# A change to a kernel

A Trainium2 kernel in raw Bass. Each change is traced through the code before it is run; then its result is given, and at the end why.

## The inputs

From the reference program:

~~~python
D_MODEL = 1024
BATCH = 1
SEQ = 256
DEPTH = 2
MIX_WIDTH = D_MODEL
MLA_HEADS = 8
MLA_V = (MIX_WIDTH // 2) // MLA_HEADS
MLA_NOPE = 64
MLA_ROPE = 32
MLA_Q_LORA = D_MODEL // 4
MLA_KV_LORA = D_MODEL // 8
FOX_HEADS = 8
FOX_HEAD_DIM = (MIX_WIDTH // 2) // FOX_HEADS
FOX_W = FOX_HEADS * FOX_HEAD_DIM
IN_SPLITS = (MLA_Q_LORA, MLA_KV_LORA, MLA_ROPE, FOX_W, FOX_W, FOX_W, FOX_HEADS)
IN_COLS = sum(IN_SPLITS)
Q_BLOCK = 128
ROPE_THETA = 10000.0
D_FF = D_MODEL * 7 // 2
N_EXPERTS = 8
TOP_K = 2
EPS = 1e-6
DEPTH_2 = 1
HEAD_DIM = 64
RWKV_HEADS = 8
RWKV_DIM = RWKV_HEADS * HEAD_DIM
LORA_W = 64
LORA_A = 64
LORA_G = 128
RWKV_COLS = 3 * RWKV_DIM + LORA_W + LORA_A + LORA_G
ATTN_PATTERNS = ((128, 1), (512, 4), (2048, 16))
ATTN_HEADS_PER_GROUP = 4
ATTN_HEADS = ATTN_HEADS_PER_GROUP * len(ATTN_PATTERNS)
ATTN_DIM = ATTN_HEADS * HEAD_DIM
ATTN_COLS = 3 * ATTN_DIM
ATTN_OUT_DIM = ATTN_HEADS_PER_GROUP * HEAD_DIM
ROT_DIM = HEAD_DIM // 4
ROPE_THETA_2 = 500000.0
def setup_inputs(seed=0):
    out = dict(first_inputs(seed))
    for name, value in second_inputs(seed + 1).items():
        if name != "x":
            out[name + "_2"] = value
    return out
def setup_inputs(seed=0):
    import zlib
    import numpy as np
    out = dict(_drawn_inputs(seed))
    spreads = {}
    factors = {'q_norm_g': 3.171,
     'norm1_g_2': 2.999,
     'a_gate0_2': 2.722,
     'gn_w_2': 25.458,
     'gn_b_2': 22.396,
     'q_norm_g_2': 6.99,
     'k_norm_g_2': 8.0,
     'b_merge_2': 6.474,
     'b_router_group_2': 33.715,
     'b_router_expert_2': 38.968,
     'norm2_g_2': 7.449}
    for name, (base, spread) in spreads.items():
        noise = np.random.default_rng([zlib.crc32(name.encode()), seed]).standard_normal(out[name].shape)
        drawn = base * np.exp(spread * noise) if base else spread * noise
        out[name] = jnp.asarray(drawn.astype(out[name].dtype))
    for name, factor in factors.items():
        out[name] = (out[name] * factor).astype(out[name].dtype)
    return out
~~~

## The kernel

This version passes the check below. Parts that the changes do not touch are left out, as marked.

~~~python
import itertools
from contextlib import ExitStack, nullcontext
import numpy as np
import concourse.bass as bass
from concourse import mybir
ALU = mybir.AluOpType
ACT = mybir.ActivationFunctionType
F32 = mybir.dt.float32
I32 = mybir.dt.int32
AX = mybir.AxisListType.X
P = 128
D = 1024
DT = D // P
T = 256
# ... lines 15 to 18 left out
HD = 64
# ... lines 20 to 31 left out
    at, out = 0, {}
# ... lines 33 to 39 left out
    at, out = 0, {}
# ... lines 41 to 58 left out
    def up(self, k=1):
        self.count += k
        return self.sem, k
    def at(self, n):
        return self.sem, n + self.base
# ... lines 64 to 78 left out
class Loads:
    def __init__(self, ring, n, slots=RING, turns=1, order=None):
        assert turns == 1 or n % slots == 0
        self.ring, self.n, self.slots, self.turns = ring, n, slots, turns
# ... lines 83 to 92 left out
        at = turn * self.n + (self.first + j)
# ... lines 94 to 109 left out
    def done(self, j, turn=0):
        return self.ring.used, turn * self.n + (self.first + j + 1)
class Pieces:
# ... lines 113 to 119 left out
        at = self.starts[j % len(self.starts)]
# ... lines 121 to 136 left out
    def head(self, sp):
        for j in range(RING):
            sp.wait_ge(*self.follows.done(j))
            self.load(sp, j)
    def ready(self, eng, j, turn=0):
        at = (self.turned + turn) * (16 * self.per) + 16 * (j // len(self.arrived) + 1)
        eng.wait_ge(self.arrived[j % len(self.arrived)], at)
        return self.place(j)
    def done(self, j, turn=0):
        return self.used, (self.turned + turn) * self.n + (j + 1)
# ... lines 147 to 165 left out
        self.ring = sb("ring", [P, RING, SLOT])
        self.weights = self.new_ring("slot", [self.ring[:, p, :] for p in range(RING)] + [None] * LATE)
        self.used = self.weights.used
        self.xT = sb("x_chan", [P, DT, T])
        self.hT = sb("h_chan", [P, DT, T])
# ... lines 171 to 173 left out
        self.amp = sb("amp", [P, 2, 2, DT])
        self.rstd = sb("rstd", [P, 4, T])
        self.bank = [ctx.enter_context(nc.psum_tensor(f"bank{i}", [P, 512], F32)) for i in range(8)]
# ... lines 177 to 206 left out
    def v(self, name, i=None):
        s = VEC[name]
        if i is None:
            return self.vec[:, s]
        return self.vec[:, s.start + i:s.start + i + 1]
# ... lines 212 to 222 left out
def keep_warm(k, bank, n):
    ident = k.t("ident")
    for _ in range(n):
        k.nc.tensor.matmul(bank[:, 0:P], ident, ident, start=True, stop=True)
def dve_modulation(k, dve, loads, slots, l, c_row, product, link, first=0):
    for j in slots:
        w = loads.ready(dve, j)
        for i in range(2):
# ... lines 231 to 235 left out
            else:
                mul.then_inc(loads.ring.used, 1)
                dve.wait_ge(*loads.done(j))
# ... lines 239 to 246 left out
def stage_setup(k, loads, nxt, side):
# ... lines 248 to 253 left out
    with nc.Block() as block:
        @block.sync
        def _(sp):
# ... lines 257 to 261 left out
            sp.dma_start(k.xT[:, :, :], k.dram["xT"][:, :, :]).then_inc(*x_arrived.up(16))
# ... lines 263 to 293 left out
class Norms:
    def __init__(self, k, square, groups, bank, lead="ones", count=None):
        self.k, self.square, self.groups, self.bank = k, square, groups, bank
        self.sq_ready, self.sum_ready = k.counter("squares_ready"), k.counter("sums_ready")
        self.var_ready, self.root_ready = k.counter("var_ready"), k.counter("root_ready")
    def act_squares(self, act):
        at = 0
# ... lines 301 to 304 left out
        k, at = self.k, 0
# ... lines 306 to 312 left out
    def dve_var(self, dve, eps=EPS):
        k = self.k
        for g, (_, _, width) in enumerate(self.groups):
            dve.wait_ge(*self.sum_ready.at(g + 1))
            k.nc.vector.tensor_scalar(k.rstd[:, g, :], self.bank[g][:, 0:T],
                                      1.0 / width, eps, ALU.mult, ALU.add).then_inc(*k.counter("dve_step").up())
            dve.wait_ge(*k.counter("dve_step").last())
            k.nc.vector.reciprocal(k.rstd[:, g, :], k.rstd[:, g, :]).then_inc(*self.var_ready.up())
# ... lines 321 to 325 left out
class StreamNorm:
    def __init__(self, k, bank):
        self.k, self.bank = k, bank
# ... lines 329 to 331 left out
    def act_square(self, act, i, src, scale=1.0):
# ... lines 333 to 340 left out
    def act_own_square(self, act, i, src):
        if i >= 2:
            act.wait_ge(*self.squares_added.at(max(1, i - 2)))
        self.k.nc.scalar.activation(self.k.rstd[:, 1 + i % 2, :], src, ACT.Square).then_inc(*self.square_ready.up())
    def dve_add(self, dve, i):
# ... lines 346 to 348 left out
        rstd = self.k.rstd
        self.k.nc.vector.tensor_tensor(rstd[:, 3, :], rstd[:, 1 + i % 2, :], rstd[:, 1 if i == 1 else 3, :], ALU.add)\
            .then_inc(*self.squares_added.up())
    def pe_sum_last(self, pe):
        ones, rstd = self.k.t("ones"), self.k.rstd
# ... lines 354 to 364 left out
    def dve_scale(self, dst, amp, signal):
        for t in range(DT):
            self.k.nc.vector.scalar_tensor_tensor(dst[:, t, :], self.k.xT[:, t, :], amp[:, t:t + 1],
                                                  self.k.rstd[:, 0, :], ALU.mult, ALU.mult).then_inc(*signal.up())
# ... lines 369 to 373 left out
class TokenNorm(StreamNorm):
    def pe_sums(self, pe):
        rstd, last = self.k.rstd, 1 + (DT - 1) % 2
# ... lines 377 to 398 left out
def stage_mixer(k, l, loads, nxt, norm, nxt_norm, side=None):
    nc = k.nc
    S = k.counter
    dve_step, act_step = S("dve_step"), S("act_step")
    tile_done, tile_out = S("tile_done"), S("tile_out")
    with ExitStack() as ctx:
# ... lines 405 to 420 left out
        banks, lat_sums = k.bank[1:6], k.bank[0]
# ... lines 422 to 431 left out
        with nc.Block() as block:
            @block.sync
            def _(sp):
# ... lines 435 to 445 left out
                if side is not None:
                    for j in range(2 * side.slots, side.n):
                        side.load(sp, j)
                    for j in range(10, loads.n):
                        sp.wait_ge(*side.done(side.n - side.slots + j - 10))
# ... lines 451 to 461 left out
            def _(pe):
                def product(n):
# ... lines 464 to 466 left out
                    if n >= NB:
                        pe.wait_ge(*tile_out.at(n - NB + 1))
# ... lines 469 to 507 left out
            def _(act):
# ... lines 509 to 515 left out
                for n, (kind, j, i) in enumerate(items):
                    act.wait_ge(*item_done(n))
                    b = banks[n % NB]
                    if kind == "query":
                        a(qm[:, i, :], b[:, 0:T], ACT.Copy, scale=96 ** -0.5).then_inc(*tile_out.up())
                    elif kind == "key":
                        a(km[0:64, i, :], b[0:64, 0:T], ACT.Copy).then_inc(*tile_out.up())
                    elif kind == "value":
                        a(vm[:, i, :], b[:, :], ACT.Copy).then_inc(*tile_out.up())
                    elif j < 2:
                        if n < 3:
                            a(sq[:, n, :], b[:, 0:T], ACT.Square).then_inc(*lat_squares.up())
                        a((cq[:, 0, :], cq[:, 1, :], ckv[:, 0, :], misc[:, :])[n], b[:, 0:T], ACT.Copy)\
                            .then_inc(*tile_out.up())
                    elif j < 8:
                        dst, h0, scale = (qf, 2, HD ** -0.5) if j < 4 else (kf, 6, 1.0)
                        h = 2 * (2 * (j - h0) + i)
                        a(dst[0:64, h, :], b[0:64, 0:T], ACT.Copy, scale=scale)
                        a(dst[0:64, h + 1, :], b[64:128, 0:T], ACT.Copy, scale=scale).then_inc(*tile_out.up())
                    else:
                        half = j - 8
                        a(vf[:, i, half * T:half * T + T], b[:, 0:T], ACT.Copy).then_inc(*tile_out.up())
# ... lines 538 to 541 left out
                    if n == 5:
                        act.wait_ge(*lat_var.at(1))
                        a(k.rstd[:, 0:2, :], k.rstd[:, 0:2, :], ACT.Sqrt).then_inc(*lat_root.up())
                    if n == 7:
                        act.wait_ge(*forget_step.at(1))
                        a(e, e, ACT.Exp, scale=-1.0).then_inc(*act_step.up())
# ... lines 548 to 550 left out
            def _(dve):
# ... lines 552 to 565 left out
                dve.wait_ge(*tile_out.at(4))
# ... lines 567 to 573 left out
                v.reciprocal(k.rstd[:, 0:2, :], k.rstd[:, 0:2, :]).then_inc(*lat_var.up())
# ... lines 575 to 590 left out
                for i in range(5):
                    if i < 4:
                        dve.wait_ge(*tile_out.at(10 + 2 * i))
# ... lines 594 to 609 left out
        def gains(t):
# ... lines 611 to 617 left out
        with nc.Block() as block:
# ... lines 619 to 622 left out
            def _(pe):
                for n in range(DT):
                    if n % 2 == 0:
                        w = slot_tiles(loads.ready(pe, 10 + n // 2))
                    if n >= 4:
                        pe.wait_ge(*S("tile_out").at(n - 3))
# ... lines 629 to 641 left out
            def _(act):
                act.wait_ge(*S("var_ready").at(1))
                nc.scalar.activation(inverse, inverse, ACT.Sqrt).then_inc(*S("lat_root").up())
                for n in range(DT):
                    act.wait_ge(*S("x_out").at(n + 1))
                    nxt_norm.act_own_square(act, n, k.xT[:, n, :])
            @block.vector
            def _(dve):
                v = nc.vector
                link = linker(dve, dve_step)
# ... lines 652 to 655 left out
                for n in range(DT):
                    dve.wait_ge(*(S("tile_done").at(n // 2 + 1) if n % 2 == 0 else loads.done(10 + n // 2)))
                    part, share = parts[n % 2], k.mod[:, l, 16 + n:17 + n]
                    v.tensor_tensor(part, out_banks[n % 4], inverse, ALU.mult).then_inc(*S("tile_out").up())
                    dve.wait_ge(*S("tile_out").last())
                    link(v.scalar_tensor_tensor(k.xT[:, n, :], part[:, 0, :], share, k.xT[:, n, :], ALU.mult, ALU.add))
                    v.scalar_tensor_tensor(k.xT[:, n, :], part[:, 1, :], share, k.xT[:, n, :], ALU.mult, ALU.add)\
                        .then_inc(*S("x_out").up())
# ... lines 664 to 679 left out
def causal_attention(k, kinds, prob, pT, sums, gains, sq, oT):
    nc = k.nc
    S = k.counter
# ... lines 683 to 692 left out
    with nc.Block() as block:
        @block.tensor
        def _(pe):
# ... lines 696 to 732 left out
            for u in range(N):
                if u + 2 < N:
                    scores(u + 2)
                if u == N - 1:
                    keep_warm(k, k.bank[0], 5)
# ... lines 738 to 741 left out
            keep_warm(k, k.bank[0], 4)
        @block.scalar
        def _(act):
# ... lines 745 to 755 left out
            def turned_out(u):
# ... lines 757 to 760 left out
                for kb in range(qb + 1):
                    last = nc.scalar.activation(turned[u % 2][:, kb, :, :],
                                                k.bank[4 + kb][:, :].rearrange("p (h n) -> p h n", h=4), ACT.Copy)
# ... lines 764 to 781 left out
        def _(dve):
            v = nc.vector
            link = linker(dve, S("dve_step"))
# ... lines 785 to 799 left out
            def values_out(u):
# ... lines 801 to 803 left out
                for i in range(2):
                    last = v.tensor_scalar(oT[:, t0 + i, qb * P:(qb + 1) * P], k.bank[6 + u % 2][:, i * P:(i + 1) * P],
                                           gains(t0 + i), None, ALU.mult)
# ... lines 807 to 818 left out
def stage_dense(k, l, loads, nxt, norm, nxt_norm):
    nc = k.nc
    S = k.counter
# ... lines 822 to 824 left out
    with ExitStack() as ctx:
# ... lines 826 to 836 left out
        with nc.Block() as block:
            @block.sync
            def _(sp):
# ... lines 840 to 845 left out
                for j in range(loads.slots, loads.n):
                    loads.load(sp, j)
                    done = j - loads.slots + 1
                    for i in range((done - 1) * 25 // 28, done * 25 // 28):
# ... lines 850 to 856 left out
            def _(act):
                norm.act_root(act)
                norm.act_shift(act, k.hT, k.mod[:, l, 24:32])
                act.wait_ge(*S("small_arrived").at(16))
                nc.scalar.activation(c_row[:, :], c_row[:, :], ACT.Silu).then_inc(*S("act_step").up())
                for c in range(FFN_CHUNKS):
                    act.wait_ge(*loads.done(where["gate", c]))
# ... lines 864 to 867 left out
                nc.scalar.activation(k.rstd[:, 0, 0:1], k.t("eps"), ACT.Sqrt)
                for t in range(DT):
                    act.wait_ge(*S("x_out").at(t + 1))
                    nxt_norm.act_own_square(act, t, k.xT[:, t, :])
            @block.tensor
            def _(pe):
                keep_warm(k, k.bank[7], 8)
                for j, (kind, c) in enumerate(pairs):
# ... lines 876 to 896 left out
                    for f in range(2):
                        for t in range(DT):
                            if j == 0 and f == 0:
                                pe.wait_ge(*S("h_ready").at(t + 1))
                            mm = nc.tensor.matmul(b[:, f * T:(f + 1) * T], w[:, t, f * P:(f + 1) * P], k.hT[:, t, :],
                                                  start=(t == 0), stop=(t == DT - 1))
                    mm.then_inc(k.used, 1)
                keep_warm(k, k.bank[6], 6)
                nxt_norm.pe_sum_last(pe)
                keep_warm(k, k.bank[6], 4)
            @block.vector
            def _(dve):
                link = linker(dve, S("dve_step"))
                norm.dve_inverse(dve, link)
                norm.dve_scale(k.hT, k.amp[:, l, 1, :], norm.scaled)
                for c in range(FFN_CHUNKS):
                    dve.wait_ge(*loads.done(where["up", c]))
                    dve.wait_ge(*silu_done.at(c + 1))
                    if c >= 2:
                        dve.wait_ge(*loads.done(where["down", c - 2]))
# ... lines 917 to 929 left out
                for t in range(DT):
                    dve.wait_ge(*(S("tile_done").at(t // 2 + 1) if t < DT - 2 else loads.done(len(pairs) - 1)))
                    nc.vector.scalar_tensor_tensor(k.xT[:, t, :], k.bank[t // 2][:, (t % 2) * T:(t % 2) * T + T],
                                                   k.mod[:, l, 40 + t:41 + t], k.xT[:, t, :], ALU.mult, ALU.add)\
                        .then_inc(*S("x_out").up())
# ... lines 935 to 937 left out
def stage_route(k, m, norm_gain, shift, norm, loads=None):
    nc = k.nc
    S = k.counter
    E, W, R = m.experts, m.width, m.router_cols
    dve_step, pe_step, act_step = S("dve_step"), S("pe_step"), S("act_step")
# ... lines 943 to 945 left out
    logit_rows = k.rstd[0:R, 1, :]
# ... lines 947 to 949 left out
    with nc.Block() as block:
# ... lines 951 to 956 left out
        def _(act):
            norm.act_root(act)
            if shift is not None:
                norm.act_shift(act, k.hT, shift)
            for n in range(4):
                tok, q = n // 2, n % 2
                act.wait_ge(*S("turn_done").at(n + 1))
                nc.scalar.activation(m.h_tok[:, tok, q * 512:(q + 1) * 512], turn_banks[n][:, :], ACT.Copy)
# ... lines 965 to 970 left out
        def _(pe):
            pe.wait_ge(*S("router_arrived").at(0))
            keep_warm(k, k.bank[7], 8)
            for t in range(DT):
                pe.wait_ge(*S("h_ready").at(t + 1))
                mm = nc.tensor.matmul(k.bank[4][0:R, 0:T], router_w[:, t, :], k.hT[:, t, :], start=(t == 0),
                                      stop=(t == DT - 1))
            mm.then_inc(*S("logits_done").up())
            for n in range(4):
# ... lines 980 to 986 left out
                for i in range(4):
                    mm = nc.tensor.transpose(turn_banks[n][:, i * P:(i + 1) * P],
                                             k.hT[:, 4 * q + i, tok * P:(tok + 1) * P], k.t("ident"))
                mm.then_inc(*S("turn_done").up())
            keep_warm(k, k.bank[5], 10)
# ... lines 992 to 998 left out
            keep_warm(k, k.bank[5], 8)
        @block.vector
        def _(dve):
            link = linker(dve, dve_step)
            v = nc.vector
            norm.dve_inverse(dve, link)
            norm.dve_scale(k.hT, norm_gain, S("h_ready") if shift is None else norm.scaled)
# ... lines 1006 to 1017 left out
                link(v.tensor_reduce(col("at"), idx, AX, ALU.min))
                link(v.tensor_tensor(hot, iota[:, :, 0:n], col("at").broadcast_to([P, TT, n]), ALU.is_equal))
                if rest is not None:
                    link(v.scalar_tensor_tensor(rest, hot, 2 * NEG, src, ALU.mult, ALU.add))
            if m.grouped:
# ... lines 1023 to 1028 left out
                v.tensor_tensor(gl, gl, col("m0").broadcast_to([P, TT, G]), ALU.subtract).then_inc(*dve_step.up())
# ... lines 1030 to 1043 left out
                v.tensor_scalar(col("at"), col("m1"), 0.0, None, ALU.mult).then_inc(*S("logit_step").up())
# ... lines 1045 to 1056 left out
    iota, idx, at = spread(k.t("iota")[:, 0:n], TT), small["idx"][:, :, 0:n], small["at"][:, :, :]
# ... lines 1058 to 1065 left out
class TokenRoute:
    def __init__(self, k, m, norm):
        S = k.counter
# ... lines 1069 to 1074 left out
        self.rows = k.rstd[0:m.router_cols, 1, :]
        self.logits = k.bank[1][:, T:T + TT * m.router_cols]
    def act(self, act):
# ... lines 1078 to 1080 left out
        for n in range(4):
            tok, q = n // 2, n % 2
            act.wait_ge(*self.tok_turned.at(n + 1))
            self.k.nc.scalar.activation(m.h_tok[:, tok, q * 512:(q + 1) * 512], self.turn_banks[n][:, :], ACT.Copy,
                                        scale=m.inverse[:, tok:tok + 1]).then_inc(*self.tok_ready.up())
# ... lines 1086 to 1089 left out
    def pe(self, pe):
# ... lines 1091 to 1097 left out
        for n in range(4):
            tok, q = n // 2, n % 2
            for i in range(4):
                mm = nc.tensor.transpose(self.turn_banks[n][:, i * P:(i + 1) * P],
                                         k.xT[:, 4 * q + i, tok * P:(tok + 1) * P], k.t("ident"))
            mm.then_inc(*self.tok_turned.up())
        keep_warm(k, k.bank[5], 10)
# ... lines 1105 to 1147 left out
        v.tensor_scalar(col["at"], col["m1"], 0.0, None, ALU.mult).then_inc(*self.logit_step.up())
# ... lines 1149 to 1172 left out
def pick_slots(k, m, experts, link):
    W, n = m.width, experts.stop - experts.start
    for t in range(TT):
        own = m.pick[:, t, experts.start * W:experts.stop * W].rearrange("p (e w) -> p e w", e=n)
        last = k.nc.vector.tensor_tensor(own, spread(k.t("iota")[:, 1:W + 1], n), spread_last(m.place[:, t, experts], W),
# ... lines 1178 to 1195 left out
def gate_turns(k, m, pe, t, banks):
    B, batches = m.block, m.experts * m.width // m.block // 4
    pe.wait_ge(*k.counter("mask_ready").at(t + 1))
    for b in range(batches):
        n = t * batches + b
        if n >= len(banks):
            pe.wait_ge(*k.counter("turn_out").at(n - len(banks) + 1))
        for i in range(4):
            mm = k.nc.tensor.transpose(banks[n % len(banks)][0:B, i * P:(i + 1) * P],
                                       m.gated[t][:, (4 * b + i) * B:(4 * b + i + 1) * B], k.t("ident"))
        mm.then_inc(*k.counter("turn_done").up())
def gate_out(k, m, act, t, banks):
    B, batches = m.block, m.experts * m.width // m.block // 4
    for b in range(batches):
        n = t * batches + b
        act.wait_ge(*k.counter("turn_done").at(n + 1))
        k.nc.scalar.activation(m.gate_t[0:B, 4 * b:4 * b + 4, t * P:(t + 1) * P],
                               banks[n % len(banks)][0:B, :].rearrange("p (g n) -> p g n", g=4), ACT.Copy)\
# ... lines 1214 to 1234 left out
class BlockWork:
    def __init__(self, k, m, loads, looped):
        S = k.counter
# ... lines 1238 to 1243 left out
        bank = k.bank
# ... lines 1245 to 1272 left out
    def pe_project(self, pe, g, first, banks, width, depth=range(DT)):
        for t in depth:
            w = self.loads.ready(pe, first + t, g).rearrange("p (i n) -> p i n", i=QUADS)
            for r in range(self.blocks):
                for i in range(QUADS):
                    mm = self.k.nc.tensor.matmul(banks[r][i * TILE:(i + 1) * TILE, 0:width],
# ... lines 1279 to 1325 left out
    def act_expert(self, act, g, gates):
        k, m = self.k, self.m
        for c in range(2):
            act.wait_ge(*self.loads.done(7 + 16 * c, g))
# ... lines 1330 to 1333 left out
            if gates and c == 0:
                act.wait_ge(*k.counter("turn_done").at(1))
                k.nc.scalar.activation(m.gate_t[0:m.width, m.experts - 1, :], self.gate_banks[0][0:m.width, 0:T],
                                       ACT.Copy).then_inc(*k.counter("turn_out").up())
# ... lines 1338 to 1382 left out
    def dve_add_mixed(self, dve, gate):
        k = self.k
        for t, q in itertools.product(range(TT), range(2)):
            dve.wait_ge(*k.counter("rows_turned").at(2 * t + q + 1))
            for i in range(4):
                own = k.xT[:, 4 * q + i, t * P:(t + 1) * P]
                last = k.nc.vector.scalar_tensor_tensor(own, self.gate_banks[q][:, i * P:(i + 1) * P],
# ... lines 1390 to 1396 left out
    def act_sums_out(self, act, g, y_ready):
        if not self.looped and g > 0:
            act.wait_ge(*self.k.counter("sums_stored").at(16 * g))
        act.wait_ge(*self.loads.done(45, g))
        for r, q in itertools.product(range(self.blocks), (2, 3)):
            last = self.k.nc.scalar.activation(self.m.y[r * TILE:(r + 1) * TILE, q * T:(q + 1) * T],
                                               self.sum_bank[r][q * TILE:(q + 1) * TILE, :], ACT.Copy)
        last.then_inc(*y_ready.up())
    def dve_sums_out(self, dve, g, y_ready):
        if not self.looped and g > 0:
            dve.wait_ge(*self.k.counter("sums_stored").at(16 * g))
        dve.wait_ge(*self.loads.done(45, g))
# ... lines 1409 to 1439 left out
    def dve_expert(self, dve, g, last, between=None):
        v, m = self.k.nc.vector, self.m
        for c in range(2):
            if c and between is not None:
                between()
            dve.wait_ge(*self.loads.done(15 + 16 * c, g))
# ... lines 1446 to 1462 left out
    at, over, n = small["l"][:, :, :], small["l2"][:, :, :], small["idx"][:, :, :]
# ... lines 1464 to 1473 left out
def stage_blocks(k, m, loads, head, again, family, residual_gate, nxt_norm):
    nc = k.nc
    S = k.counter
# ... lines 1477 to 1496 left out
    with nc.Block() as block:
        @block.sync
        def _(sp):
# ... lines 1500 to 1505 left out
            with sp.If(fullest > W):
                sp.wait_ge(*loads.done(45, G - 1))
# ... lines 1508 to 1515 left out
        def _(pool):
            pool.wait_ge(*S("rows_placed").at(1))
            for t in range(TT):
                for r in range(2):
                    nc.gpsimd.indirect_dma_start(k.dram["rows"][:, :], bass.IndirectOffsetOnAxis(
# ... lines 1521 to 1526 stand in the diff
                main.pe_gather(pe, 0, half)
            fullest = pe.value_load(m.fullest_int[0:1, 0:1], min_val=0, max_val=T)
            for g in range(G):
                main.pe_expert(pe, g, g == 0, g + 1 == G)
            with pe.If(fullest > W):
# ... lines 1532 to 1550 left out
                for i in range(2):
                    mm = nc.tensor.matmul(tail_bank[q][:, i * T:(i + 1) * T], m.y[:, (2 * q + i) * P:(2 * q + i + 1) * P],
                                          m.gate_t[0:W, G - 1, :], start=True, stop=True)
                mm.then_inc(*main.spread_done.up())
            for t in range(DT):
                pe.wait_ge(*final_ready.at(t + 1))
# ... lines 1557 to 1563 stand in the diff
                main.act_expert(act, g, g == 0)
                if g + 1 < G:
                    main.act_sums_out(act, g, main.y_ready)
                    main.act_store_sums(act, g)
            nc.scalar.activation(k.rstd[:, 0, 0:1], k.t("eps"), ACT.Sqrt)
            fullest = act.value_load(m.fullest_int[0:1, 0:1], min_val=0, max_val=T)
# ... lines 1570 to 1581 left out
            for t in range(DT):
                act.wait_ge(*S("x_out").at(t + 1))
                nxt_norm.act_own_square(act, t, k.xT[:, t, :])
                if t >= 3:
                    act.wait_ge(*final_used.at(t - 2))
                nc.scalar.activation(final_sq[t % 3], k.xT[:, t, :], ACT.Square, scale=k.v("final_g", t))\
                    .then_inc(*final_ready.up())
        @block.vector
        def _(dve):
            v = nc.vector
            link = linker(dve, S("dve_step"))
# ... lines 1593 to 1601 left out
            def add_gated(link):
                for t in range(DT):
                    link(v.scalar_tensor_tensor(k.xT[:, t, :], m.acc[:, t, :], residual_gate[:, t:t + 1],
                                                k.xT[:, t, :], ALU.mult, ALU.add))
# ... lines 1606 to 1614 left out
            more_link = linker(dve, k.counter("dve_step"))
# ... lines 1616 to 1646 left out
            for t in range(DT):
                dve.wait_ge(*main.spread_done.at(t // 2 + 1))
                v.scalar_tensor_tensor(k.xT[:, t, :], tail_bank[t // 2][:, (t % 2) * T:(t % 2 + 1) * T],
                                       residual_gate[:, t:t + 1], k.xT[:, t, :], ALU.mult, ALU.add)\
                    .then_inc(*S("x_out").up())
# ... lines 1652 to 1658 left out
class LaneWork:
    def __init__(self, k, m, loads, looped):
        S = k.counter
# ... lines 1662 to 1670 left out
        bank = k.bank
# ... lines 1672 to 1674 left out
    def at(self, j, g):
        return (j, g) if self.looped else (g * self.per_group + j, 0)
# ... lines 1677 to 1700 left out
    def act_turned(self, act, g):
        act.wait_ge(*self.turn_done.at(g + 1))
        self.k.nc.scalar.activation(self.m.gate_t[:, :], self.turn_bank[:, 0:T], ACT.Copy)\
# ... lines 1704 to 1765 left out
    def act_group(self, act, g):
        act.wait_ge(*self.loads.done(*self.at(self.per_proj - 1, g)))
# ... lines 1768 to 1777 left out
    def dve_group(self, dve, g, last=False):
# ... lines 1779 to 1783 left out
        dve.wait_ge(*self.loads.done(*self.at(self.up_end - 1, g)))
# ... lines 1785 to 1793 left out
    def dve_sum_out(self, dve, g, half):
        dve.wait_ge(*self.loads.done(*self.at(self.up_end + (half + 1) * self.per_half - 1, g)))
        self.k.nc.vector.tensor_copy(self.m.y[:, half * 512:(half + 1) * 512], self.k.bank[half][:, :])\
            .then_inc(*self.y_ready.up())
    def dve_collect(self, dve, g, quarters):
        xT = self.k.xT
        for q in quarters:
            dve.wait_ge(*self.spread_done.at(g * 4 + (q + 1)))
            self.k.nc.vector.tensor_tensor(xT[:, 2 * q:2 * q + 2, :],
                                           self.spread_bank[q % 2][:, :].rearrange("p (t n) -> p t n", t=2),
                                           xT[:, 2 * q:2 * q + 2, :], ALU.add).then_inc(*self.acc_done.up())
def stage_lanes(k, m, loads, again, family, out, route):
    nc = k.nc
    S = k.counter
# ... lines 1808 to 1824 left out
    def write_out(sp, q):
        sp.dma_start(out[:, 2 * q:2 * q + 2, :], k.xT[:, 2 * q:2 * q + 2, :]).then_inc(*S("out").up(16))
    with nc.Block() as block:
        @block.sync
        def _(sp):
# ... lines 1830 to 1834 left out
            with sp.If(fullest > W):
                sp.wait_ge(*loads.done(loads.n - 1))
# ... lines 1837 to 1874 left out
        def _(dve):
            v = nc.vector
            link = linker(dve, S("dve_step"))
# ... lines 1878 to 1895 left out
            more_link = linker(dve, k.counter("dve_step"))
# ... lines 1897 to 1912 left out
class Mixture:
    def __init__(self, k, ctx, name, experts, width, router_name, router_cols, grouped, h_tok=None):
# ... lines 1915 to 1937 left out
        else:
# ... lines 1939 to 1946 left out
            self.chosen_sums = [x[:, :, :].rearrange("p t n -> p (t n)").rearrange("p (t n) -> p t n", t=TT)
                                for x in (k.hT, self.acc)]
            self.silu, self.hidden = sb("silu", [P, blocks, WIDE]), sb("hidden", [P, blocks, WIDE])
            self.turned = sb("turned", [P, blocks, WIDE + NARROW])
            spare = k.hT[:, :, :].rearrange("p t n -> p (t n)")
            own = [spare[:, t * E * width:(t + 1) * E * width] for t in range(2048 // (E * width))]
            self.gated = own[0:TT] if len(own) > 1 else own * TT
def stage_wide_mixture(k, m, gain, shift, loads, nxt, residual_gate, norm, nxt_norm):
    nc = k.nc
    stage_route(k, m, gain, shift, norm)
    def head(sp):
        for j in range(nxt.slots):
            sp.wait_ge(*loads.done(32 + j, m.experts - 1))
            nxt.load(sp, j)
    family = m.name + "_more_"
    ring = k.new_ring(family + "slot", [k.ring[:, p, :] for p in range(RING - 2, RING)])
# ... lines 1963 to 1969 left out
    ring = k.new_ring(family + "slot", [k.ring[:, p, :] for p in range(3)])
    again = []
    for r in range(1, -(-T // m.width)):
        ring.skipped = loads.first + loads.skipped - ring.ordered
# ... lines 1974 to 1980 left out
def stage_hybrid(k, loads, nxt, nxt_norm):
    nc = k.nc
    with ExitStack() as ctx:
        def sb(name, shape, dt=F32):
            return ctx.enter_context(nc.sbuf_tensor(f"hyb_{name}", shape, dt))
        mixed = k.late_mixed.rearrange("p (n t) -> p n t", n=14)
# ... lines 1987 to 1991 left out
        acc = k.hT
# ... lines 1993 to 1999 left out
        rec = Recurrence(k, mixed, g, tab2, flat, whole, v_back)
        hybrid_front(k, loads, rec, gate, qk, v_tok, dilated, tab2, trig)
        hybrid_attention(k, qk, v_tok, dilated, lent, o, fin)
        rec.scan(loads)
        hybrid_merge(k, loads, nxt, rec, o, fin, gate, acc, nxt_norm)
U_TILES = (12, 13, 4, 5, 6, 7, 0, 1, 2, 3, 8, 9, 10, 11)
# ... lines 2006 to 2011 stand in the diff
    mixed, g, v_back = rec.mixed, rec.g, rec.v_back
    r, kx, v_ = mixed[:, 0:4, :], mixed[:, 4:8, :], mixed[:, 8:12, :]
    at, bt, rt, kt = rec.at, rec.bt, rec.rt, rec.kt
    lw, ag, L = (k.ring[:, 5 + i, :].rearrange("p (n t) -> p n t", n=8) for i in range(3))
    sq = k.ring[:, 5:7, :].rearrange("p s n -> p (s n)")[:, 0:3072].rearrange("p (t n) -> p t n", t=12)
    lora = k.ring[:, 12, :]
    kd = k.ring[:, 12, :].rearrange("p (n t) -> p n t", n=8)
    kk = k.ring[:, 13, 0:1024].rearrange("p (n t) -> p n t", n=4)
    tmp = k.ring[:, 13, 1024:2048].rearrange("p (n t) -> p n t", n=4)
    raw = k.ring[:, 9, 0:4 * (T + 2)].rearrange("p (i n) -> p i n", i=4)
# ... lines 2022 to 2028 stand in the diff
    NB = len(banks)
    decay_bank, gate_bank = k.bank[5], k.bank[6]
    pair_banks = [b[:, :].rearrange("p (t n) -> p t n", t=2) for b in (k.bank[7], k.bank[0], k.bank[5], k.bank[6])]
    c = float(np.exp(-0.5))
    tile_done, tile_out, mixed_ready = S("tile_done"), S("tile_out"), S("mixed_ready")
    lora_done, lora_out, inputs_ready = S("lora_done"), S("lora_out"), S("inputs_ready")
    g_done, g_out = S("g_done"), S("g_out")
    keys_ready, key_squares, key_sums, key_roots = S("keys_ready"), S("key_squares"), S("key_sums"), S("key_roots")
    log_ready, exp_done, prepared = S("log_ready"), S("exp_done"), S("prepared")
# ... lines 2038 to 2040 left out
    def done(n):
        return tile_done.at(n // 2 + 1) if n % 2 == 0 else loads.done(n // 2)
# ... lines 2043 to 2048 left out
    with nc.Block() as block:
# ... lines 2050 to 2059 left out
        def _(pe):
            def lora_product(i):
# ... lines 2062 to 2064 left out
                nc.tensor.matmul(decay_bank[:, 0:T], lora[0:64, cols], mixed[0:64, 12, :], start=True, stop=True)
                nc.tensor.matmul(gate_bank[:, 0:T], lora[64:128, cols], mixed[64:128, 12, :], start=True,
                                 stop=True).then_inc(*lora_done.up())
            def g_products():
                pe.wait_ge(*S("lora_arrived").at(16))
                pe.wait_ge(*inputs_ready.at(2))
                for i in range(4):
                    mm = nc.tensor.matmul(pair_banks[i // 2][:, i % 2, :], lora[:, 1024 + i * P:1024 + (i + 1) * P],
                                          mixed[:, 13, :], start=True, stop=True)
# ... lines 2074 to 2089 left out
                    pe.wait_ge(*(key_roots.at(1) if j < 2 else bonus_out.at(1) if j < 4 else root_ready.at(j - 3)))
                    nc.tensor.matmul(pair_banks[j % 4], k.t("heads2"), sq[:, pair(j), :], start=True, stop=True)\
                        .then_inc(*sums_ready.up())
            def rot_products(js):
                for j in js:
                    pe.wait_ge(*scaled.at(j + 1))
# ... lines 2096 to 2102 stand in the diff
                b = banks[n % NB]
# ... lines 2104 to 2113 stand in the diff
                mm.then_inc(*(tile_done.up() if n % 2 == 0 else (k.used, 1)))
                if n == 4:
                    g_products()
                if 4 <= n < 12:
                    lora_product(n - 4)
                if n == 10:
# ... lines 2120 to 2129 left out
                    rot_products(range(4, 6))
        @block.scalar
        def _(act):
            a = nc.scalar.activation
            act.wait_ge(*S("var_ready").at(1))
            a(inner, inner, ACT.Sqrt).then_inc(*S("outer_ready").up())
# ... lines 2136 to 2149 stand in the diff
                    half = (n - QK_END) // 2
                    a(v_tok[:, n % 2, half * T:half * T + T], b, ACT.Copy).then_inc(*tile_out.up())
                else:
                    a(gate[:, n - V_END, :], b, ACT.Sigmoid, bias=k.v("b_merge", n - V_END)).then_inc(*tile_out.up())
                if n == 1:
                    act.wait_ge(*S("angle_ready").at(1))
                    a(sin, sin, ACT.Sin)
                    a(cos, cos, ACT.Sin).then_inc(*S("trig_ready").up())
                if n == 2:
                    act.wait_ge(*mixed_ready.at(1))
                    a(mixed[0:64, 12, :], mixed[0:64, 12, :], ACT.Tanh).then_inc(*inputs_ready.up())
                    act.wait_ge(*mixed_ready.at(2))
                    a(mixed[:, 13, :], mixed[:, 13, :], ACT.Sigmoid).then_inc(*inputs_ready.up())
                if n == 4:
                    act.wait_ge(*g_done.at(1))
                    a(g[:, 0:2, :], pair_banks[0], ACT.Copy)
                    a(g[:, 2:4, :], pair_banks[1], ACT.Copy).then_inc(*g_out.up())
# ... lines 2167 to 2179 left out
                if n == 18:
                    act.wait_ge(*log_ready.at(1))
                    a(rt, L, ACT.Exp, scale=-c).then_inc(*exp_done.up())
                if n == 19:
                    a(at, at, ACT.Exp, scale=-c).then_inc(*exp_done.up())
                    a(bt, L, ACT.Exp, scale=c).then_inc(*exp_done.up())
                if n == 26:
                    act.wait_ge(*prepared.at(1))
                    act.wait_ge(*tile_out.at(QK_END))
# ... lines 2189 to 2191 left out
                if n in (29, 30, 31):
                    for j in {29: (0, 1), 30: (2, 3), 31: (4, 5)}[n]:
                        act.wait_ge(*sums_ready.at(j + 1))
                        a(sq[:, pair(j), :], pair_banks[j % 4], ACT.Sqrt, scale=1.0 / HD, bias=k.t("eps"))\
                            .then_inc(*root_ready.up())
        @block.vector
        def _(dve):
            v = nc.vector
            link = linker(dve, S("dve_step"))
            def mix(n):
                i = U_TILES[n]
                dve.wait_ge(*tile_out.at(n + 1))
                link(v.scalar_tensor_tensor(mixed[:, i, :], raw[:, n % 4, 0:T], k.v("mu_prev", i), mixed[:, i, :],
# ... lines 2205 to 2215 stand in the diff
            v.memset(raw[:, :, 0:1], 0.0)
# ... lines 2217 to 2222 stand in the diff
            mix(0)
            mix(1)
            dve.wait_ge(*S("outer_ready").at(2))
            link(v.reciprocal(outer, outer))
            for t in range(DT):
                v.scalar_tensor_tensor(k.xT[:, t, :], k.xT[:, t, :], k.v("final_g", t), outer, ALU.mult, ALU.mult)\
                    .then_inc(*S("dve_step").up())
# ... lines 2230 to 2257 left out
            for t in range(4):
                last = v.scalar_tensor_tensor(tmp[:, t, :], tmp[:, t, :], k.v("r_k", t), r[:, t, :], ALU.mult,
                                              ALU.mult)
            last.then_inc(*bonus_ready.up())
            v.tensor_copy(v_back[:, :, :], v_[:, :, ::-1]).then_inc(*S("dve_step").up())
# ... lines 2263 to 2267 left out
            for d in range(2):
# ... lines 2269 to 2271 left out
                last = v.tensor_tensor(bt[:, s, :], bt[:, s, :], turned(ag[:, s, :], d), ALU.mult)
# ... lines 2273 to 2276 left out
            for i in range(2):
                last = v.tensor_tensor(rec.bonus[:, pair(i), :], pair_banks[2 + i], v_[:, pair(i), :], ALU.mult)
# ... lines 2279 to 2294 left out
def hybrid_attention(k, qk, v_tok, dilated, lent, out, fin):
    nc = k.nc
    S = k.counter
# ... lines 2298 to 2302 left out
    scores_done, scores_out, max_ready = S("tile_done"), S("tile_out"), S("max_ready")
    exp_done, prob_ready = S("exp_done"), S("prob_ready")
    turn_done, turn_out, o_done, o_out = S("turn_done"), S("turn_out"), S("o_done"), S("o_out")
    with nc.Block() as block:
# ... lines 2307 to 2311 left out
        def _(pe):
# ... lines 2313 to 2345 left out
            for i in range(N):
                if i + 2 < N:
                    scores(i + 2)
                if i == 0:
                    keep_warm(k, k.bank[7], 7)
                if i == N - 1:
                    keep_warm(k, k.bank[0], 4)
# ... lines 2353 to 2357 left out
        def _(act):
# ... lines 2359 to 2362 left out
            def turned_out(i):
# ... lines 2364 to 2366 left out
                for b in range(2):
                    last = nc.scalar.activation(pT[i % 2][:, 3 * b:3 * b + 3, :],
                                                k.bank[4 + b][:, 0:3 * P].rearrange("p (i n) -> p i n", i=3),
                                                ACT.Copy)
# ... lines 2371 to 2377 left out
        def _(dve):
            v = nc.vector
            link = linker(dve, S("dve_step"))
# ... lines 2381 to 2414 left out
def hybrid_merge(k, loads, nxt, rec, o, fin, gate, acc, nxt_norm):
    nc = k.nc
    S = k.counter
    y, bonus, g = rec.y, rec.bonus, rec.g
    sq = k.late[:, LATE, 0:4 * T].rearrange("p (n t) -> p n t", n=4)
    inverse, eps = k.rstd[:, 0, :], rec.tab2[:, 0:1]
# ... lines 2421 to 2426 left out
    tile_done, tile_out, merge_done, merge_out = S("tile_done"), S("tile_out"), S("rot_done"), S("gate_out")
    centre_done, squares_ready, sums_ready = S("z_done"), S("squares_ready"), S("sums_ready")
    root_ready, inverse_ready, back_done, y_ready = S("lat_root"), S("var_ready"), S("turn_done"), S("y_final")
    with nc.Block() as block:
        @block.sync
        def _(sp):
# ... lines 2433 to 2440 left out
            sp.wait_ge(*loads.done(ATTN_OUT))
# ... lines 2442 to 2448 left out
            sp.wait_ge(*loads.done(loads.n - 1))
            nxt.load(sp, 19)
        @block.tensor
        def _(pe):
# ... lines 2453 to 2479 left out
            for n in range(DT):
                w = loads.ready(pe, RWKV_OUT + n // 4).rearrange("p (t m) -> p t m", t=4)[
                    :, :, (n % 4) * P:(n % 4) * P + P]
                if n >= 4:
                    pe.wait_ge(*tile_out.at(n - 3))
# ... lines 2485 to 2509 left out
        def _(act):
# ... lines 2511 to 2515 left out
            nc.scalar.activation(inverse, head_sums, ACT.Sqrt, scale=1.0 / HD, bias=eps).then_inc(*root_ready.up())
            for n in range(DT):
                act.wait_ge(*merge_out.at(n + 1))
                nxt_norm.act_own_square(act, n, k.xT[:, n, :])
        @block.vector
        def _(dve):
            v = nc.vector
            link = linker(dve, S("dve_step"))
            def gate_attention(n):
                dve.wait_ge(*(attn_done.at(n + 1) if n < DT - 1 else loads.done(ATTN_OUT)))
# ... lines 2526 to 2528 left out
            for i in range(2):
                dve.wait_ge(*squares_ready.at(i + 1))
                v.tensor_tensor(y[:, pair[i], :], centred[i], g[:, pair[i], :], ALU.mult)\
                    .then_inc(*S("dve_step").up())
# ... lines 2533 to 2547 left out
            for n in range(DT):
                dve.wait_ge(*(tile_done.at(n + 1 - n // 4) if n % 4 < 3 else loads.done(RWKV_OUT + n // 4)))
                v.tensor_tensor(gate[:, n, :], k.bank[n % 4][:, 0:T], gate[:, n, :], ALU.mult)\
                    .then_inc(*tile_out.up())
                dve.wait_ge(*tile_out.last())
                v.tensor_tensor(acc[:, n, :], acc[:, n, :], gate[:, n, :], ALU.add).then_inc(*S("h_ready").up())
            for n in range(DT):
                dve.wait_ge(*(merge_done.at(n // 2 + 1) if n % 2 == 0 else loads.done(MERGE_OUT + n // 2)))
                v.tensor_tensor(k.xT[:, n, :], k.bank[4 + n % 4][:, 0:T], k.xT[:, n, :], ALU.add)\
# ... lines 2557 to 2560 left out
class Recurrence:
    def __init__(self, k, mixed, g, tab2, flat, whole, v_back):
        self.k, self.mixed, self.g, self.tab2, self.flat = k, mixed, g, tab2, flat
        self.whole, self.v_back = whole, v_back
        self.at, self.bt, self.rt, self.kt = (k.ring[:, 8 + i, :].rearrange("p (n t) -> p n t", n=8)
                                              for i in range(4))
        self.y, self.bonus, self.v = mixed[:, 0:4, :], mixed[:, 4:8, :], mixed[:, 8:12, :]
        self.decay_end = k.rstd[:, 0, 0:32].rearrange("p (n c) -> p n c", n=8)
    def scan(self, loads):
        k = self.k
        nc = k.nc
        S = k.counter
# ... lines 2573 to 2580 left out
        state = [k.rstd[:, 2:4, :].rearrange("p s n -> p (s n)").rearrange("p (n t) -> p n t", n=8),
                 self.whole[:, :, :]]
        masks = self.tab2
        at, bt, rt, kt = self.at, self.bt, self.rt, self.kt
        banks = [b[:, :].rearrange("p (n t) -> p n t", n=8) for b in k.bank]
        a_bank, b_bank, c_bank = (banks[0], banks[3]), (banks[1], banks[4]), (banks[2], banks[5])
        row_bank, mask_bank = banks[6], banks[7]
# ... lines 2588 to 2615 left out
        def product(bank, a, b, first=True, last=True):
# ... lines 2617 to 2647 left out
        with nc.Block() as block:
# ... lines 2649 to 2731 left out
            def _(act):
                def copy(dst, bank, signal):
                    nc.scalar.activation(dst, bank, ACT.Copy).then_inc(*signal.up())
# ... lines 2735 to 2769 left out
            def _(dve):
                v = nc.vector
                link = linker(dve, S("dve_step"))
# ... lines 2773 to 2829 left out
def program(nc, dram, out):
    with ExitStack() as ctx:
# ... lines 2832 to 2842 left out
        for name, n, ring, turns in plan:
# ... lines 2844 to 2866 left out
        with ExitStack() as stage:
            m = Mixture(k, stage, "moe1", 8, 96, "router1", 8, False)
            stage_wide_mixture(k, m, k.amp[:, 1, 1, :], k.mod[:, 1, 24:32], wide, loads["hybrid"],
# ... lines 2870 to 2963 left out
def kernel(**inputs):
# ... lines 2965 to 2976 left out
    for name, key in (("final_g", "final_norm_g"), ("norm1", "norm1_g_2"), ("norm2", "norm2_g_2"),
# ... lines 2978 to 3003 left out
        add(np.concatenate([ukv, np.zeros_like(ukv)], axis=1).reshape(1, P, SLOT))
# ... lines 3005 to 3013 left out
    arrays = {
        "stream": stream, "vec": vec, "tab": tables(), "c_row": x["c"].reshape(D),
        "xT": np.ascontiguousarray(x["x"][0].T.reshape(DT, P, T).transpose(1, 0, 2)),
# ... lines 3017 to 3049 left out
~~~

## The check

Each version is built for the chip and then run in the instruction-level simulator with its race detector on. The run must end, and the outputs must be finite and agree with the reference within bounds. A version can fail by a data race, a semaphore race, a deadlock, NaN or inf, wrong values, a read of memory that it has not written, or a refusal by the build. The simulator fills memory that was never written with NaN and refuses most reads of bytes that still belong to an earlier tile.

## Change 1, to the kernel above

~~~diff
--- before.py
+++ after.py
@@ -1521,6 +1521,14 @@
                         ap=m.row_int[:, t, r:r + 1], axis=0), m.h_tok[:, t, :], None)\
                         .then_inc(*S("scattered").up(16))
             main.pool_fetch_sums(pool)
+            gains, plain = k.amp[:, 0, 0, :], k.ring[:, 10, :].rearrange("p (t n) -> p t n", t=DT)
+            nc.gpsimd.tensor_tensor(gains, k.v("final_g"), k.v("norm1"), ALU.mult).then_inc(*S("gains_ready").up())
+            pool.wait_ge(*S("gains_ready").at(1))
+            for t in range(DT):
+                pool.wait_ge(*S("x_out").at(t + 1))
+                nc.gpsimd.tensor_scalar(plain[:, t, :], k.xT[:, t, :], gains[:, t:t + 1], None, ALU.mult)\
+                    .then_inc(*S("plain_ready").up())
+            pool.wait_ge(*S("plain_ready").at(DT))
         @block.tensor
         def _(pe):
             for half in range(2):
@@ -1557,7 +1565,6 @@
                 nc.tensor.matmul(k.bank[1][:, 0:T], k.t("ones"), final_sq[t % 3], start=(t == 0), stop=(t == DT - 1))\
                     .then_inc(*final_used.up())
             nxt_norm.pe_sum_last(pe)
-            keep_warm(k, k.bank[6], 4)
         @block.scalar
         def _(act):
             for g in range(G):
@@ -2006,6 +2013,7 @@
 NU = len(U_TILES)
 QK_END, V_END = NU + 12, NU + 18
 K_READY = 6
+PLAIN = 3
 def hybrid_front(k, loads, rec, gate, qk, v_tok, dilated, tab2, trig):
     nc = k.nc
     S = k.counter
@@ -2022,7 +2030,8 @@
     angle, turns = k.ring[:, 8, 0:T], k.ring[:, 8, T:2 * T]
     cos, sin = trig[:, 0, :], trig[:, 1, :]
     outer, inner = k.rstd[:, 0, :], k.rstd[:, 1, :]
-    gains, own_share = k.rstd[:, 2, 0:DT], k.rstd[:, 2, 16:16 + 14]
+    gains, own_share = k.amp[:, 0, 0, :], k.rstd[:, 2, 16:16 + 14]
+    plain = k.ring[:, 10, :].rearrange("p (t n) -> p t n", t=DT)
     reset = tab2[:, RESET]
     first_sum, second_sum = k.bank[0][:, 0:T], k.bank[1][:, 0:T]
     banks = k.bank[1:5]
@@ -2096,7 +2105,6 @@
                     pe.wait_ge(*(root_ready.at(6) if j < 4 else rot_out.at(j - 3)))
                     nc.tensor.matmul(pair_banks[j % 4], k.t("rot2"), qk[:, pair(j), :], start=True, stop=True)\
                         .then_inc(*rot_done.up())
-            keep_warm(k, k.bank[7], 9)
             for n in range(48):
                 if n % 2 == 0:
                     w = slot_tiles(loads.ready(pe, n // 2))
@@ -2104,10 +2112,10 @@
                 if n >= NB:
                     pe.wait_ge(*tile_out.at(n - NB + 1))
                 for t in range(DT):
-                    if n == 0:
+                    if n == PLAIN:
                         pe.wait_ge(*S("h_ready").at(t + 1))
                     m = n % 2
-                    lhsT, rhs = w[:, t, m * P:(m + 1) * P], k.hT[:, t, :]
+                    lhsT, rhs = w[:, t, m * P:(m + 1) * P], (plain if n < PLAIN else k.hT)[:, t, :]
                     if QK_END <= n < V_END:
                         lhsT, rhs = k.hT[:, t, m * P:(m + 1) * P], w[:, t, :]
                     mm = nc.tensor.matmul(b[:, 0:T], lhsT, rhs, start=(t == 0), stop=(t == DT - 1))
@@ -2136,14 +2144,15 @@
             a(outer, first_sum, ACT.Sqrt, scale=1.0 / D, bias=k.t("eps")).then_inc(*S("outer_ready").up())
             act.wait_ge(*S("var_ready").at(2))
             for n in range(48):
-                act.wait_ge(*done(n))
+                act.wait_ge(*(S("plain_out").at(n + 1) if n < PLAIN else done(n)))
                 b = banks[n % NB][:, 0:T]
                 if n < NU:
                     if n >= 4:
                         act.wait_ge(*mixed_ready.at(n - 3))
                     i = U_TILES[n]
-                    a(raw[:, n % 4, 1:T + 1], b, ACT.Copy)
-                    a(mixed[:, i, :], b, ACT.Identity, scale=own_share[:, i:i + 1]).then_inc(*tile_out.up())
+                    if n >= PLAIN:
+                        a(raw[:, n % 4, 1:T + 1], b, ACT.Copy)
+                    a(mixed[:, i, :], raw[:, n, 1:T + 1] if n < PLAIN else b, ACT.Identity, scale=own_share[:, i:i + 1]).then_inc(*tile_out.up())
                 elif n < QK_END:
                     a(qk[:, n - NU, :], b, ACT.Copy).then_inc(*tile_out.up())
                 elif n < V_END:
@@ -2205,11 +2214,14 @@
                                             ALU.mult, ALU.add))
                 v.scalar_tensor_tensor(mixed[:, i, :], raw[:, n % 4, 2:T + 2], k.v("mu_next", i), mixed[:, i, :],
                                        ALU.mult, ALU.add).then_inc(*mixed_ready.up())
-            v.tensor_tensor(gains, k.v("final_g"), k.v("norm1"), ALU.mult).then_inc(*S("dve_step").up())
+            def plain_out(n):
+                dve.wait_ge(*done(n))
+                v.tensor_tensor(raw[:, n, 1:T + 1], banks[n][:, 0:T], inner, ALU.mult).then_inc(*S("plain_out").up())
             link(v.tensor_scalar(inner, first_sum, EPS / D, EPS * EPS, ALU.mult, ALU.add))
             v.scalar_tensor_tensor(inner, second_sum, 1.0 / D, inner, ALU.mult, ALU.add).then_inc(*S("var_ready").up())
             dve.wait_ge(*S("outer_ready").at(1))
             link(v.reciprocal(inner, inner))
+            plain_out(0)
             for t in range(DT):
                 v.scalar_tensor_tensor(k.hT[:, t, :], k.xT[:, t, :], gains[:, t:t + 1], inner, ALU.mult, ALU.mult)\
                     .then_inc(*S("h_ready").up())
@@ -2217,6 +2229,8 @@
             v.memset(raw[:, :, T + 1:T + 2], 0.0)
             link(v.tensor_tensor(own_share, k.v("mu_prev"), k.v("mu_next"), ALU.add))
             v.tensor_scalar(own_share, own_share, -1.0, 1.0, ALU.mult, ALU.add).then_inc(*S("var_ready").up())
+            for n in range(1, PLAIN):
+                plain_out(n)
             dve.wait_ge(*S("small_arrived").at(16))
             dve_angles(k, link, cos, sin, angle, turns, k.t("freq2"))
             v.tensor_copy(angle, cos).then_inc(*S("angle_ready").up())
~~~

### Trace

1. The hunks, in order.
- Pool in `stage_blocks`: writes `gains` = `k.amp[:, 0, 0, :]` ([P, 8]) and `plain` = ring slot 10 as [P, 8, 256]. It adds semaphores `gains_ready` and `plain_ready`, and waits on `x_out`.
- PE in `stage_blocks`: drops `keep_warm(k, k.bank[6], 4)` after `pe_sum_last`.
- New constant `PLAIN = 3`.
- Names in `hybrid_front`: `gains` moves from `k.rstd[:, 2, 0:DT]` to `k.amp`; `plain` names slot 10.
- PE in `hybrid_front`: drops nine warm matmuls on `k.bank[7]`.
- PE tile loop: the `h_ready` waits move from n = 0 to n = 3, and tiles 0 to 2 take `plain` as the moving operand.
- ACT: tiles 0 to 2 wait on `plain_out` and read `raw` instead of the bank.
- DVE: the `gains` product goes; `plain_out(n)` multiplies `banks[n][:, 0:T]` by `inner` into `raw`; `plain_out(0)` comes before the `h_ready` loop.
- DVE: `plain_out(1)` and `plain_out(2)` follow the second `var_ready` increment.

2. Pool, `gains`. Are the eight columns complete before they serve as a scalar? The product increments `gains_ready`, and `pool.wait_ge(*S("gains_ready").at(1))` stands before the loop. The Trainium skill's page "GPSIMD Engine Reference" says that consecutive Pool instructions are no barrier between cores; here there is a wait, and each core also reads only its own partitions. The printed `amp` reads are `k.amp[:, l, 1, :]` in the dense stage and `k.amp[:, 1, 1, :]` for moe1, neither of which is row (0, 0). `gains` lies in SBUF, as do `k.vec`, `k.xT` and the ring, so no Pool operand is in PSUM.

3. Pool, `plain`. Sizes: 8 × 256 = 2048 elements per partition, matching `tmp`'s 1024:2048 end. For t = 0 Pool waits `x_out.at(1)`, for t = 4 `x_out.at(5)`, for t = 7 `x_out.at(8)`. DVE writes `k.xT[:, t, :]` and increments `x_out` on that same instruction, so each read follows its write. ACT also only reads `k.xT`.

4. Could slot 10 still hold expert weights or receive a new one? `x_out` follows `spread_done`, which PE issues after all `main.pe_expert` calls and the `If`, so the main weights have been read. The extra rounds use `RING - 2` to `RING`. The next stream's slots are not printed, but `hybrid_front` already uses ring slots from 5 upward as scratch (`lw`, `ag`, `L` at 5 to 7, `at` to `kt` at 8 to 11). Nothing printed puts a load on slot 10.

5. Does `plain` reach PE complete? Pool ends with `pool.wait_ge(*S("plain_ready").at(DT))`, so all eight products have landed before Pool leaves the block. PE reads them in the next block. The later user of slot 10 is `rt`, written at ACT n = 18, far behind `tile_out(3)`.

6. The removed warm matmuls carried no wait or increment. Banks 6 and 7 lose only writes that no printed line reads.

7. Arithmetic. The old operand was `xT * gains * inner`; `inner` varies along tokens, the free axis of the product. So W·(xT·gains) multiplied by `inner` afterwards is the same value, up to rounding. `raw[:, n, 1:T+1]` gets it and `mixed` takes `raw` times `own_share`. The two agree for n = 0, 1, 2, none of which is in the swapped range `QK_END <= n < V_END`.

8. Semaphores for the early tiles. `done(0)` is `tile_done.at(1)`, `done(1)` is `loads.done(0)`, `done(2)` is `tile_done.at(2)`. DVE increments `plain_out` to 1, then `h_ready` to 8, `var_ready` to 2, then `plain_out` to 2 and 3. ACT waits `var_ready` 2, then `plain_out` 1, 2, 3. PE needs `h_ready` at n = 3 and `tile_out.at(1)` at n = 4. `h_ready` depends on `plain_out(0)`, which depends on PE n = 0 only. There is no cycle.

9. `raw` rows. Tile 4 writes `raw[:, 0]` after `mixed_ready.at(1)`, which is the mix of tile 0. Rows 1 and 2 are guarded by `mixed_ready.at(2)` and `.at(3)`. `mix(0)` waits `tile_out.at(1)`, which ACT increments after its `plain_out` wait. These orders hold.

10. Where do tiles 0 to 2 land? `banks = k.bank[1:5]`, so tile 0 is in bank 1, tile 1 in bank 2, tile 2 in bank 3. On the same lines stands `first_sum, second_sum = k.bank[0][:, 0:T], k.bank[1][:, 0:T]`. Tile 0 and `second_sum` are the same bytes: bank 1, columns 0 to 255, all partitions.

11. Who still reads `second_sum` in this block? DVE does: `v.scalar_tensor_tensor(inner, second_sum, 1.0 / D, inner, ALU.mult, ALU.add)`. The value was left there by the previous stage's `nc.tensor.matmul(k.bank[1][:, 0:T], k.t("ones"), final_sq[t % 3], ...)`.

12. What holds PE's tile 0 behind that read? Before the change, the first matmul waited `h_ready.at(1)`, which DVE increments after computing `inner`, so the read was over. After it, n = 0 passes only `loads.ready(pe, 0)`, a DMA arrival semaphore for weights; `if n >= NB` is false for n = 0 (NB = 4), and `if n == PLAIN` is false. The product helpers are only defined above the loop, and the warm matmuls there are gone. DVE must first finish a linked `tensor_scalar` before it even issues the read.

13. Could weight arrival imply the read? The sync engine's lines in this block are left out, but slot 0 of the stream is loaded by the previous stage's `head(sp)`, `nxt.load(sp, j)` after `loads.done(32 + j, ...)`, with no link to a DVE read in the later block. The data is likely there at block entry. So PE's first matmul, with `start=True`, can overwrite the sum while or before DVE reads it.

14. The page "PSUM — Partial Sum Buffer" adds that TensorE writing and VectorE reading one bank and quadrant at once is itself a collision. ACT's `first_sum` reads are in bank 0, which tiles 0 to 2 do not touch.

15. Does `plain_out(0)` help? It waits for PE, after the read on DVE. It orders DVE behind PE, not PE behind DVE, so the write-after-read stays open.

16. Weighing. The Pool side, the scaling and the semaphore counts close. The unordered pair is PE's tile 0 write against DVE's read of `second_sum` in bank 1, present on every schedule at the start of `hybrid_front`. Wrong values in `inner` could follow, but the race detector should meet the pair first. The forecast is a data race.

Verdict before the run: it fails with a data race (chance of passing: 4 in 100).

### Result

The version failed with a data race.

~~~text
PsumBankConflict: PSUM bank conflict (core 0): DVE READ(bank1) and the earlier PE WRITE(bank1) both use PSUM bank 1, partitions 0-31, and nothing orders them: the earlier instruction is PE instruction #7373 and engine DVE is only synchronized with PE instructions through #7372.
Prior Instruction I-15020 :  PE Matmult wait:S[slot_arrived0]>=112 out=[dt.float32@bank1_set:[[512, 128], [1, 256]]] in=[dt.float32@ring_set+20480:[[28672, 128], [1, 256]], dt.float32@ring_set:[[28672, 128], [1, 128]]] start_tensor_calc=True stop_tensor_calc=False tile_size=(128, 128) tile_position=(0, 0) 
Current Instruction I-15738 : DVE TensorScalarPtr wait:S[dve_step]>=227 out=[dt.float32@rstd_set+256:[[1024, 128], [1, 256]]] in=[dt.float32@bank1_set:[[512, 128], [1, 256]], 0.0009765625, dt.float32@rstd_set+256:[[1024, 128], [1, 256]]] op0=AluOpType.mult reverse0=False op1=AluOpType.add reverse1=False apply_transpose=False is_tensor_scalar_addr=False is_scalar_tensor_tensor=True is_tensor_tensor_scan=False negate_second_output=False  update:S[var_ready]++1
~~~

## Trying a fix

Steps 10 to 13 found it: PE #7373, start_tensor_calc=True, writes bank1 behind slot_arrived0>=112 only, and the DVE TensorScalarPtr reading bank1 updates var_ready. PE can wait for that first increment; waiting for h_ready before tile 0 would deadlock, since DVE raises it only after `plain_out(0)`, which waits for tile 0.

~~~diff
--- before.py
+++ after.py
@@ -2106,4 +2106,5 @@
                     nc.tensor.matmul(pair_banks[j % 4], k.t("rot2"), qk[:, pair(j), :], start=True, stop=True)\
                         .then_inc(*rot_done.up())
+            pe.wait_ge(*S("var_ready").at(1))
             for n in range(48):
                 if n % 2 == 0:
~~~

The first var_ready increment rides on DVE's read of second_sum, so tile 0 now follows it. DVE reaches that instruction without any PE work of this block, so no cycle arises. The second increment comes from DVE after the counted one, so the wait stays sound. Tile 4 reuses bank 1 only after tile_out, which follows plain_out. The remaining risk lies in left-out users of ring slot 10 and row (0, 0) of k.amp; it looks small. Chance of passing: 87 in 100.

The patched version passed the check.

The run confirms that PE's wait on the first `var_ready` increment orders the pair; the patched version was not run on a chip. It cures the fault and keeps the three early tiles. It gives up the overlap of tile 0 with DVE's two steps up to and including the read of `second_sum`. The wait could also stand under `if n == 0` before the first matmul. No run tested the Pool hunk or the dropped warm matmuls alone.

## Why change 1 failed

The rule is that a PSUM bank may pass, within the same 32 partitions, from a VectorE read to a TensorE write only behind an order between the two engines. It comes from the check's bank test, and the Trainium skill's page "PSUM — Partial Sum Buffer" agrees: overlapping accesses to one bank and quadrant collide, and the read can return wrong data. Even without overlap in time, a matmul with `start=True` that comes first replaces the sum before it is read. A chip could compute a wrong `inner` either way (not run). Before the change, `h_ready.at(1)` at n = 0 protected the read, since DVE raised it after `inner` was finished.

The trace in hindsight. The forecast of a data race was right, and steps 10 and 12 decided it; both hold. Step 13 could not see this block's sync lines and judged from the printed `head(sp)` that the weights were likely present at block entry; the message shows that the arrival wait supplied no order with DVE. Step 4 left the next stream's load slots open and step 6 left unseen readers. The patched version touches neither, so its pass shows that the check finds no fault there.

To carry over. When a wait is moved to a later loop trip, list everything it ordered besides its named operand, such as earlier reads of the PSUM bank that the first trips now write, and find another order for each pair that the move leaves without one.
